# A change to a kernel

A Trainium2 kernel in Tile. Each change is traced through the code before it is run; then its result is given, and at the end why.

## The inputs

From the reference program:

~~~python
D_MODEL = 1024
BATCH = 1
SEQ = 512
DEPTH = 2
HEAD_DIM = 64
SWA_HEADS = 6
SWA_KV_HEADS = 2
SWA_GROUP = SWA_HEADS // SWA_KV_HEADS
SWA_WINDOW = 128
DIL_WINDOWS = (128, 512, 2048)
DIL_RATES = (1, 4, 16)
DIL_GROUPS = 3
DIL_HEADS_PER_GROUP = 2
DIL_HEADS = DIL_GROUPS * DIL_HEADS_PER_GROUP
MEM_HEADS = 4
MEM_LEN = 256
N_BUCKETS = 32
MAX_DISTANCE = 2048
SELF_HEADS = SWA_HEADS + DIL_HEADS
FFN_DIM = 2816
BLOCK = 128
N_BRANCH = 3
N_SANDWICH = 6
EPS = 1e-6
A_Q = SWA_HEADS * HEAD_DIM
A_KV = SWA_KV_HEADS * HEAD_DIM
B_W = DIL_HEADS * HEAD_DIM
C_W = MEM_HEADS * HEAD_DIM
P_IN = A_Q + 2 * A_KV + 3 * B_W + C_W
kernel_name = "hybrid_swa_dilated_memory_macaron_block"
_drawn_inputs = setup_inputs
def setup_inputs(seed: int = 0) -> dict:
    key = jax.random.key(seed)
    ks = jax.random.split(key, 20)
    f32 = jnp.float32
    def nrm(k, shape, fan_in):
        return jax.random.normal(k, shape, f32) * (fan_in ** -0.5)
    return {
        "x": jax.random.normal(ks[0], (BATCH, SEQ, D_MODEL), f32),
        "mem": jax.random.normal(ks[1], (BATCH, MEM_LEN, D_MODEL), f32),
        "rel_bias": 0.5 * jax.random.normal(ks[2], (N_BUCKETS, SELF_HEADS), f32),
        "norm_gain": 1.0 + 0.05 * jax.random.normal(ks[3], (DEPTH, N_SANDWICH, D_MODEL), f32),
        "mem_norm_gain": 1.0 + 0.05 * jax.random.normal(ks[4], (DEPTH, D_MODEL), f32),
        "w_ffn1_in": nrm(ks[5], (DEPTH, D_MODEL, 2 * FFN_DIM), D_MODEL),
        "w_ffn1_out": nrm(ks[6], (DEPTH, FFN_DIM, D_MODEL), FFN_DIM),
        "w_in": nrm(ks[7], (DEPTH, D_MODEL, P_IN), D_MODEL),
        "sinks": 0.5 * jax.random.normal(ks[8], (DEPTH, SWA_HEADS), f32),
        "w_mem_kv": nrm(ks[9], (DEPTH, D_MODEL, 2 * C_W), D_MODEL),
        "w_gate": nrm(ks[10], (DEPTH, D_MODEL, N_BRANCH * D_MODEL), D_MODEL),
        "b_gate": 0.01 * jax.random.normal(ks[11], (DEPTH, N_BRANCH, D_MODEL), f32),
        "w_br_a": nrm(ks[12], (DEPTH, A_Q, D_MODEL), A_Q),
        "w_br_b": nrm(ks[13], (DEPTH, B_W, D_MODEL), B_W),
        "w_br_c": nrm(ks[14], (DEPTH, C_W, D_MODEL), C_W),
        "w_o": nrm(ks[15], (DEPTH, D_MODEL, D_MODEL), D_MODEL),
        "w_ffn2_in": nrm(ks[16], (DEPTH, D_MODEL, 2 * FFN_DIM), D_MODEL),
        "w_ffn2_out": nrm(ks[17], (DEPTH, FFN_DIM, D_MODEL), FFN_DIM),
    }
def setup_inputs(seed=0):
    import zlib
    import numpy as np
    out = dict(_drawn_inputs(seed))
    spreads = {}
    factors = {'sinks': 5.46, 'b_gate': 8.0}
    for name, (base, spread) in spreads.items():
        noise = np.random.default_rng([zlib.crc32(name.encode()), seed]).standard_normal(out[name].shape)
        drawn = base * np.exp(spread * noise) if base else spread * noise
        out[name] = __import__('jax').numpy.asarray(drawn.astype(out[name].dtype))
    for name, factor in factors.items():
        out[name] = (out[name] * factor).astype(out[name].dtype)
    return out
~~~

## The kernel

This version passes the check below. Parts that the changes do not touch are left out, as marked.

~~~python
import heapq
from contextlib import ExitStack, contextmanager
import concourse.bass as bass
import concourse.tile as tile
from concourse import mybir
from concourse._compat import with_exitstack
F32 = mybir.dt.float32
F32R = mybir.dt.float32r
AF = mybir.ActivationFunctionType
ALU = mybir.AluOpType
PSUM = bass.MemoryType.PSUM
P = 128
S = 512
HF = 256
KD = 8
DEPTH = 2
EPS = 1e-6
N_BIG, N_RAW, N_WH, N_WL = 63, 7, 4, 4
AHEAD = 300
# ... lines 20 to 24 left out
N_OH = 1084
class Plan:
    ENGINES = ("tensor", "vector", "scalar", "gpsimd", "sync")
    class _Engine:
        def __init__(self, plan, name):
            self._plan, self._name = plan, name
        def __getattr__(self, op):
            return lambda *a, **k: self._plan._record(self._name, op, a, k)
    class _Pool:
        def __init__(self, plan, pool, bufs, turns):
            self.plan, self.pool, self.bufs, self.turns = plan, pool, bufs, turns
        def tile(self, shape, dtype, name, tag="t", bufs=None):
            kw = {} if bufs is None else {"bufs": bufs}
            t = self.pool.tile(shape, dtype, tag=tag, name=name, **kw)
            home = (self.pool.name if hasattr(self.pool, "name") else id(self.pool), tag)
            self.plan.home[t.tensor.name] = home
            self.plan.slots[home] = bufs or self.bufs
            self.plan.turns[home] = self.turns
            return t
    def __init__(self, tc, ctx):
# ... lines 45 to 51 stand in the diff
        kw = {"space": space} if space is not None else {}
        return Plan._Pool(self, self.ctx.enter_context(self.tc.tile_pool(name=name, bufs=bufs, **kw)), bufs, turns)
    @contextmanager
    def ranked(self, delta):
        at = self.rank
# ... lines 57 to 62 stand in the diff
        yield
        self.also = set()
    @staticmethod
    def _box(ap):
        dims = [tuple(d) for d in ap.ap]
# ... lines 68 to 76 left out
        for _, c in list(ap.ap)[1:]:
            n *= c
        return n
    def _record(self, engine, op, a, k):
# ... lines 81 to 87 left out
        preds, tiles = set(self.also), set()
        for group, write in ((ins, False), (outs, True)):
            for ap in group:
                if ap.tensor.name not in self.home:
                    continue
                name, p0, p1, f0, f1 = self._box(ap)
# ... lines 94 to 106 left out
        self.ops.append((engine, op, a, k, cost, preds, [t for t in tiles if t in self.home], self.rank))
# ... lines 108 to 131 left out
    def run(self):
# ... lines 133 to 136 left out
        uses, first, last = {}, {}, {}
        for i, (_, _, _, _, _, preds, tiles, rank) in enumerate(ops):
# ... lines 139 to 145 left out
        queue, place = {}, {}
# ... lines 147 to 185 left out
        while len(order) < n:
# ... lines 187 to 224 left out
            while events and events[0][0] <= now:
                _, kind, i = heapq.heappop(events)
# ... lines 227 to 243 left out
def trunk(ctx, tc, xT, memT, rel, gains, mgains, sinks, bgate, w1i, w1o, wz, wkv, wg, wbr, wo, w2i, w2o,
# ... lines 245 to 248 left out
    big = pool("big", N_BIG)
    raw = pool("raw", N_RAW, turns=True)
    whp = pool("whp", N_WH, turns=True)
    wlp = pool("wlp", N_WL, turns=True)
    scr = pool("scr", 10)
    sml = pool("sml", 4)
    mmp = pool("mmp", 4, PSUM, turns=True)
    scp = pool("scp", 2, PSUM, turns=True)
    ptp = pool("ptp", 1, PSUM, turns=True)
    op = pool("op", 1, PSUM, turns=True)
    dram = pool("dram", 1, bass.MemoryType.DRAM)
    def bank(pool_, name):
        return pool_.tile([P, 512], F32, tag="b", name=name)
# ... lines 262 to 269 stand in the diff
    nc.vector.memset(ones, 1.0)
    warm = const.tile([P, 1], F32, tag="warm", name="warm")
    nc.scalar.activation(warm, ones, AF.Silu)
    mhalf = const.tile([P, 8], F32, tag="mhalf", name="mhalf")
    nc.vector.memset(mhalf, -0.5)
    mg = const.tile([P, DEPTH * KD], F32, tag="mg", name="mg")
# ... lines 276 to 284 left out
    def gcol(l, n, f):
        c = (l * 6 + n) * KD + f
        return gt[:, c:c + 1]
    def parts2(r, n, nm):
        h = whp.tile([P, 1024], F32R, tag="wh", name="wh_" + nm)
        lo = wlp.tile([P, 1024], F32R, tag="wl", name="wl_" + nm)
        nc.scalar.copy(h[:, :n], r[:, :n])
        nc.vector.tensor_tensor(lo[:, :n], r[:, :n], h[:, :n].bitcast(F32), op=ALU.subtract)
        return h, lo
    def load(src, nm):
# ... lines 295 to 301 stand in the diff
                nc.sync.dma_start(r[:, :kk * n].rearrange("p (k n) -> p k n", n=n), src[:, k0:k0 + kk])
                h, lo = parts2(r, kk * n, f"{nm}_{k0}")
                res += [(h[:, k * n:(k + 1) * n], lo[:, k * n:(k + 1) * n]) for k in range(kk)]
        return res
    class Block:
        def __init__(self, src, c0, c, nm):
            self.src, self.c0, self.c, self.nm, self.raws = src, c0, c, nm, {}
        def raw(self, i, j):
            if (i, j) not in self.raws:
                n = self.c * 256
                r = raw.tile([P, 1024], F32, tag="raw", name=f"raw{i}{j}_{self.nm}")
                nc.sync.dma_start(r[:, :n], self.src[2 * i + j, :, self.c0 * 256:self.c0 * 256 + n])
                self.raws[i, j] = r
            return self.raws[i, j]
        def sum(self, a, b, op, nm):
            n = self.c * 256
            s = raw.tile([P, 1024], F32, tag="raw", name=f"{nm}_{self.nm}")
            nc.gpsimd.tensor_tensor(s[:, :n], a[:, :n], b[:, :n], op=op)
            return s
        def parts(self, r, nm):
            return parts2(r, self.c * 256, f"{nm}_{self.nm}")
    def at(w, p, b):
# ... lines 324 to 330 stand in the diff
        t1, t3, t2, t4 = ta[:, :HF], ta[:, HF:], tb[:, :HF], tb[:, HF:]
        nc.gpsimd.tensor_tensor(t1, b12, b11, op=ALU.subtract)
        nc.gpsimd.tensor_tensor(t2, b22, t1, op=ALU.subtract)
        nc.gpsimd.tensor_tensor(t3, b22, b12, op=ALU.subtract)
        nc.gpsimd.tensor_tensor(t4, b21, t2, op=ALU.subtract)
        f = {}
        def two(src, keys, n):
            h = big.tile([P, S], F32R, tag="b", name=f"fh_{keys[0]}{nm}")
            if n == HF:
                hh, hl = h[:, :HF], h[:, HF:]
            else:
                hh, hl = h, big.tile([P, S], F32R, tag="b", name=f"fl_{keys[0]}{nm}")
            nc.scalar.copy(hh, src)
# ... lines 344 to 351 stand in the diff
    def product(bk, w, pairs, key, first):
        for p, f in enumerate(pairs):
            for b in range(2):
                dst = bk[:, b * HF:(b + 1) * HF]
                wh, wl = at(w, p, b)
                xh, xl = f[key]
                end = p == len(pairs) - 1 and b == 1
                nc.tensor.matmul(dst, wh, xh, start=first and p == 0 and b == 0, stop=False, skip_group_check=not first)
# ... lines 360 to 366 stand in the diff
            w7 = blk.parts(s3, "s3")
            s1 = blk.sum(blk.raw(1, 0), blk.raw(1, 1), ALU.add, "s1")
            w5 = blk.parts(s1, "s1")
            s2 = blk.sum(s1, a11, ALU.subtract, "s2")
            w6 = blk.parts(s2, "s2")
            w2 = blk.parts(blk.raw(0, 1), "a12")
            w4 = blk.parts(blk.raw(1, 1), "a22")
            s4 = blk.sum(blk.raw(0, 1), s2, ALU.subtract, "s4")
            w3 = blk.parts(s4, "s4")
        A, D = bank(mmp, "A" + nm), bank(mmp, "D" + nm)
        C, B = bank(mmp, "C" + nm), bank(mmp, "B" + nm)
# ... lines 378 to 384 left out
        nc.vector.tensor_tensor(fg, fg, C, op=ALU.add)
# ... lines 386 to 394 left out
    def split(src, nm):
        h = big.tile([P, S], F32R, tag="b", name="h_" + nm)
        lo = big.tile([P, S], F32R, tag="b", name="l_" + nm)
        nc.scalar.copy(h, src)
        nc.vector.tensor_tensor(lo, src, h.bitcast(F32), op=ALU.subtract)
        return h, lo
    def mm3(dst, w, wc, x, tok, first, last):
        wh, wl = w
        xh, xl = x
        nc.tensor.matmul(dst, wh[:, wc], xh[:, tok], start=first, stop=False)
        nc.tensor.matmul(dst, wh[:, wc], xl[:, tok], start=False, stop=False)
        nc.tensor.matmul(dst, wl[:, wc], xh[:, tok], start=False, stop=last)
    ALL = slice(0, S)
    HALVES = (slice(0, HF), slice(HF, S))
    def cols(j):
        return slice(j * P, (j + 1) * P)
    def group(specs, xs, tok, kouter, nm):
        n = tok.stop - tok.start
        per = 512 // n if kouter else 1
        res = []
        for i in range(len(specs)):
            if i % per == 0:
                b = bank(mmp, f"{nm}{i}")
            res.append(b[:, i % per * n:(i % per + 1) * n])
        K = len(xs)
        if kouter:
            order = [(k, i) for k in range(K) for i in range(len(specs))]
        else:
            order = [(k, i) for i in range(len(specs)) for k in range(K)]
        for k, i in order:
            w, j = specs[i]
            mm3(res[i], w[k], cols(j), xs[k], tok, k == 0 and i % per == 0, k == K - 1 and i % per == per - 1)
        return res
    def rstd_cols(accs, n, nm):
        c = n // P
        st = bank(ptp, "st_" + nm)
        for i in range(c):
            for j, a in enumerate(accs):
                nc.tensor.matmul(st[:, i:i + 1], a[:, i * P:(i + 1) * P], ones, start=j == 0,
                                 stop=j == len(accs) - 1)
        v = sml.tile([P, 4], F32, tag="var", name="var_" + nm)
        nc.vector.tensor_scalar(v[:, :c], st[:, :c], 1.0 / (KD * P), EPS, op0=ALU.mult, op1=ALU.add)
# ... lines 437 to 570 stand in the diff
                nc.scalar.activation(s, A[:, :HF], AF.Silu)
                nc.vector.tensor_tensor(u[0][:, HALVES[0]], A[:, HF:], s, op=ALU.mult)
            def others(i, half, x, y):
                t = x if (i, half) == (1, 1) else big.tile([P, S], F32, tag="b", name="c")
                nc.vector.tensor_tensor(t, x, y, op=ALU.add)
                nc.scalar.activation(t[:, :HF], t[:, :HF], AF.Silu)
                nc.vector.tensor_tensor(u[i][:, HALVES[half]], t[:, :HF], t[:, HF:], op=ALU.mult)
            quarters(blk, h.pairs, f"{g}{nm}", c11, others)
            return u
        def take(s, key, src, first):
            if first:
                acc[s][key] = big.tile([P, S], F32, tag="b", name=f"{key}{s}{nm}")
# ... lines 583 to 585 left out
        def weights(blk, keys, have):
            res = {}
            for key in keys:
# ... lines 589 to 594 left out
                if key == "s4":
                    have["s4"] = blk.sum(blk.raw(0, 1), have["s2"], ALU.subtract, "s4")
                src = have[key] if key[0] == "s" else blk.raw(int(key[1]) - 1, int(key[2]) - 1)
                res[key] = blk.parts(src, key)
            return res
        def out_chunk(ci, pairs):
            c0, cn = CHUNKS[ci]
# ... lines 602 to 608 stand in the diff
                take(s, "E", A, first)
                product(D, w["s3"], pairs, "t3", True)
                take(s, "F", D, first)
                product(C, w["s1"], pairs, "t1", True)
                take(s, "F", C, False)
                product(B, w["s2"], pairs, "t2", True)
                take(s, "E", B, False)
                product(A, w["a12"], pairs, "b21", False)
                take(s, "A", A, first)
                product(D, w["a22"], pairs, "t4", False)
                take(s, "D", D, first)
                product(C, w["s4"], pairs, "b22", False)
# ... lines 621 to 632 stand in the diff
                product(A, w["a11"], pairs, "b11", True)
                take(s, "E", A, False)
                product(D, w["s3"], pairs, "t3", True)
                take(s, "F", D, False)
                product(B, w["s2"], pairs, "t2", True)
                take(s, "E", B, False)
                nc.vector.tensor_tensor(acc[s]["D"], acc[s]["D"], acc[s]["E"], op=ALU.add)
                for key in "FC":
                    nc.gpsimd.tensor_tensor(acc[s][key], acc[s][key], acc[s]["E"], op=ALU.add)
                product(A, w["a12"], pairs, "b21", False)
# ... lines 643 to 675 stand in the diff
                u = gated(g)
                pairs.append(combine(u[0], u[1], f"u{g}{nm}"))
                if g == 1 and aside is not None:
                    aside()
            if ci < len(CHUNKS) - 1:
                out_chunk(ci, pairs)
# ... lines 682 to 709 stand in the diff
        t = scr.tile([P, HF], F32, tag="s", name=f"mem{f}{nm}")
        nc.sync.dma_start(t, memT[f * P:(f + 1) * P, :])
        return t
# ... lines 713 to 719 stand in the diff
        nc.scalar.copy(Rm, b[:, :HF])
    def memory(l):
        hs = []
        with nc.ranked(-AHEAD):
            for f in range(KD):
                m = mem_tile(f, f"l{l}")
                t = big.tile([P, 2, HF], F32R, tag="b", name=f"mh{f}{l}")
# ... lines 727 to 731 left out
        kc = big.tile([P, 2, HF], F32, tag="b", name=f"kc{l}")
# ... lines 733 to 739 left out
        for j in range(2):
            p = b[:, j * HF:(j + 1) * HF]
            for k in range(KD):
                mm3(p, hs[k], cols(j), w[k], slice(0, HF), k == 0, k == KD - 1)
            nc.scalar.activation(vc[:, j], p, AF.Copy, scale=rm[:, j:j + 1])
        return kc, vc
    bt = dram.tile([5, P, S], F32, tag="bt", name="bt")
# ... lines 747 to 783 stand in the diff
            nc.sync.dma_start(t, bt[i])
            BT.append(t)
        def z_at(nme, half):
            rate = {"qb1": 4, "kb1": 4, "vb1": 4, "qb2": 16, "kb2": 16, "vb2": 16}.get(nme, 1)
            if nme not in Z:
                Z[nme] = big.tile([P, S], F32, tag="b", name=f"{nme}{nm}")
            if rate == 1:
                return Z[nme][:, HALVES[half]], lambda v: v
# ... lines 792 to 804 stand in the diff
                    o, v = z_at(names[2 * b], 0)
                    nc.scalar.copy(o, v(A[:, b * HF:(b + 1) * HF]))
            def others(i, half, x, y):
                for b in range(2):
                    o, v = z_at(names[2 * b + i], half)
                    c = slice(b * HF, (b + 1) * HF)
                    nc.vector.tensor_tensor(o, v(x[:, c]), v(y[:, c]), op=ALU.add)
            quarters(Block(wz[l, u], 0, 4, f"z{u}{nm}"), h.pairs, f"z{u}{nm}", c11, others)
# ... lines 813 to 819 left out
        def soft(nblk, src, bias, scol, name):
            mx = sml.tile([P, 4], F32, tag="mx", name="mx" + name, bufs=6)
            for i, (sp, w) in enumerate(src):
                if bias is not None:
                    s = scr.tile([P, 256], F32, tag="s", name="s" + name)
                    nc.vector.tensor_tensor_reduce(out=s[:, :w], in0=sp, in1=bias[:, bias.shape[1] - w:],
                                                   scale=1.0, scalar=-3e38, op0=ALU.add, op1=ALU.max,
# ... lines 827 to 830 left out
            nm_ = sml.tile([P, 4], F32, tag="nm", name="nm" + name, bufs=6)
# ... lines 832 to 856 left out
        def parts(g):
            return slice(64 * g, 64 * g + 64), slice(64 - 64 * g, 128 - 64 * g)
# ... lines 859 to 959 left out
        def attend_dil(V):
# ... lines 961 to 993 left out
            lo = sml.tile([P, 4, 2], F32, tag="lo", name="lo" + nm)
# ... lines 995 to 1007 left out
            for gi in range(3):
# ... lines 1009 to 1011 left out
                    lhs = sml.tile([P, 2, 64], F32, tag="fl", name=f"fl{gi}{i}{nm}")
# ... lines 1013 to 1015 left out
                ob = big.tile([P, S], F32, tag="b", name=f"obn{gi}{nm}")
                rate = (1, 4, 16)[gi]
                if rate == 1:
                    nc.vector.tensor_tensor(ob, t, b, op=ALU.mult)
                else:
                    nc.vector.tensor_tensor(ob.rearrange("p (i r) -> p r i", r=rate),
                                            t.rearrange("p (r i) -> p r i", r=rate),
# ... lines 1023 to 1031 stand in the diff
        z_group(3, ["vb1", "qb2", "kb2", "vb2"])
        vb = [token_major(f"vb{i}") for i in range(3)]
        attend_dil(vb)
        last_exp = [i for i, o in enumerate(nc.ops) if o[1] == "activation" and o[2][2] == AF.Exp]
        G, M = {}, []
        order = [("a", 0), ("a", 1), ("a", 2), ("b", 0), ("b", 1), ("b", 2), ("c", 0), ("c", 1)]
        spans = {0: (0, 3), 1: (3, 6), 2: (6, 8)}
        def gates(u):
            blocks = [divmod(2 * u + b, 3) for b in range(2)]
# ... lines 1041 to 1062 left out
        def merge(fp):
            w = load(wbr[l, fp], f"br{fp}{nm}")
            for j in range(2):
                f = 2 * fp + j
                acc = None
                for br in (2, 0, 1):
# ... lines 1069 to 1072 left out
                    if acc is None:
                        acc = t
                    else:
                        nc.gpsimd.tensor_tensor(acc, acc, t, op=ALU.add)
                M.append(acc)
        for u in range(6):
            gates(u)
# ... lines 1080 to 1111 stand in the diff
          450, 609, 825, 1117, 1513]
def _constants():
    import numpy as np
    p = np.arange(P)[:, None]
    x = np.arange(P)[None, :]
    cs = np.zeros((P, C_N), np.float32)
    cs[:, C_ID:C_ID + P] = p == x
# ... lines 1119 to 1126 left out
    oh = np.zeros((33, N_OH), np.float32)
# ... lines 1128 to 1136 left out
def kernel(**inputs):
# ... lines 1138 to 1141 left out
    L = DEPTH
    cs, oh = _constants()
# ... lines 1144 to 1152 left out
    wi = a["w_in"].reshape(L, 8, P, 2048)
    qa = wi[..., :384].reshape(L, 8, P, 2, 3, 64).transpose(0, 1, 2, 4, 3, 5).reshape(L, 8, P, 3, P)
    rest = wi[..., 384:].reshape(L, 8, P, 13, P)
    ka, va, qb, kb, vb, qc = (rest[:, :, :, i:j] for i, j in ((0, 1), (1, 2), (2, 5), (5, 8), (8, 11), (11, 13)))
    order = [qc, qa, ka, va, qb[:, :, :, 0:1], kb[:, :, :, 0:1], vb[:, :, :, 0:1], qb[:, :, :, 1:2],
             kb[:, :, :, 1:2], vb[:, :, :, 1:2], qb[:, :, :, 2:3], kb[:, :, :, 2:3], vb[:, :, :, 2:3]]
    wz = quarters(np.concatenate(order, axis=3), 4)
# ... lines 1160 to 1183 left out
    for name, v in arrays.items():
        v = np.ascontiguousarray(v)
        ins[f"in_{name}"] = v
        args.append(nc.dram_tensor(f"in_{name}", v.shape, mybir.dt.from_np(v.dtype), kind="ExternalInput").ap())
    args.append(nc.dram_tensor("out_xT", (1024, S), F32, kind="ExternalOutput").ap())
# ... lines 1189 to 1192 left out
~~~

## The check

Each version is built for the chip and then run in the instruction-level simulator with its race detector on. The run must end, and the outputs must be finite and agree with the reference within bounds. A version can fail by a data race, a semaphore race, a deadlock, NaN or inf, wrong values, a read of memory that it has not written, or a refusal by the build. The simulator fills memory that was never written with NaN and refuses most reads of bytes that still belong to an earlier tile. Tile gives a tile its slot at its first write; tiles of one tag take their slots in the order in which the code first writes them, while other ready work may be reordered; a deadlock over slots is found when the kernel is built. The race detector takes semaphore waits and drains, with what follows from them, as order. Queue order serves between TensorE's matmuls and transposes, except in the row-tile case below; on another engine it does not order a compute instruction's write after an earlier compute instruction's read, whatever the distance. It also counts as data races, when nothing orders them, two engines on one PSUM bank and 32-partition quadrant, reads included; two matmuls from different row tiles of one tiling mode into one bank and quadrant; and two Pool instructions in which different Q7 cores both read or both write the same 16 partitions, the cores being counted from each operand's start partition. A wait on an engine's compute instruction covers its earlier compute instructions. Most reads of SBUF or PSUM bytes last written under another tensor's name are refused, padding included.

## Change 1, to the kernel above

~~~diff
--- before.py
+++ after.py
@@ -45,7 +45,7 @@
         self.tc, self.ctx = tc, ctx
         self.ops, self.hist = [], {}
         self.home, self.slots, self.turns = {}, {}, {}
-        self.rank, self.also = 0, set()
+        self.rank, self.low, self.also = 0, -1 << 30, set()
         for e in self.ENGINES:
             setattr(self, e, Plan._Engine(self, e))
     def pool(self, name, bufs, space=None, turns=False):
@@ -57,6 +57,12 @@
         self.rank = at + delta
         yield
         self.rank = at
+    @contextmanager
+    def ahead(self, delta):
+        at = self.rank
+        self.rank = max(at + delta, self.low)
+        yield
+        self.low, self.rank = self.rank, at
     @contextmanager
     def behind(self, ops):
         self.also = set(ops)
@@ -262,8 +268,15 @@
     gt = const.tile([P, DEPTH * 6 * KD], F32, tag="gt", name="gt")
     with nc.ranked(-2 * AHEAD):
         nc.sync.dma_start(gt, gains)
-    X = [None] * KD
-    spilled = [xT[f * P:(f + 1) * P, :] for f in range(KD)]
+    X = [[None] * 4 for _ in range(2)]
+    def granule(dr, half, m):
+        v = dr.rearrange("(s b i p) n -> s i p b n", s=2, b=2, i=2, p=P)
+        return v[m // 2, m % 2][:, :, half * HF:(half + 1) * HF]
+    def blocks(t):
+        return t.rearrange("p (b n) -> p b n", n=HF)
+    spilled = [[(granule(xT, half, m), True) for m in range(4)] for half in range(2)]
+    def place(f):
+        return 2 * (f // 4) + f % 2, slice(f % 4 // 2 * HF, f % 4 // 2 * HF + HF)
     cs = const.tile([P, C_N], F32, tag="cs", name="cs")
     ident = cs[:, C_ID:C_ID + P]
     ones = const.tile([P, 1], F32, tag="ones", name="ones")
@@ -295,7 +308,7 @@
         kt, n = src.shape[1:]
         step = 1024 // n
         res = []
-        with nc.ranked(-AHEAD):
+        with nc.ahead(-AHEAD):
             for k0 in range(0, kt, step):
                 kk = min(step, kt - k0)
                 r = raw.tile([P, 1024], F32, tag="raw", name=f"raw_{nm}_{k0}")
@@ -324,7 +337,7 @@
         c = slice((2 * p + b) * P, (2 * p + b + 1) * P)
         return w[0][:, c], w[1][:, c]
     FACTORS = ("b11", "b21", "b22", "t1", "t2", "t3", "t4")
-    def combine(u0, u1, nm):
+    def combine(u0, u1, nm, own=True):
         b11, b12, b21, b22 = u0[:, :HF], u0[:, HF:], u1[:, :HF], u1[:, HF:]
         ta = big.tile([P, S], F32, tag="b", name="ta_" + nm)
         tb = big.tile([P, S], F32, tag="b", name="tb_" + nm)
@@ -344,8 +357,9 @@
             nc.vector.tensor_tensor(hl, src, hh.bitcast(F32), op=ALU.subtract)
             for i, key in enumerate(keys):
                 f[key] = (hh[:, i * HF:(i + 1) * HF], hl[:, i * HF:(i + 1) * HF])
-        two(u0[:, :HF], ["b11"], HF)
-        two(u1, ["b21", "b22"], S)
+        if own:
+            two(u0[:, :HF], ["b11"], HF)
+            two(u1, ["b21", "b22"], S)
         two(ta, ["t1", "t3"], S)
         two(tb, ["t2", "t4"], S)
         return f
@@ -360,7 +374,7 @@
                 nc.tensor.matmul(dst, wh, xl, start=False, stop=False, skip_group_check=not first)
                 nc.tensor.matmul(dst, wl, xh, start=False, stop=end, skip_group_check=not first)
     def quarters(blk, pairs, nm, c11, others):
-        with nc.ranked(-AHEAD):
+        with nc.ahead(-AHEAD):
             a11 = blk.raw(0, 0)
             w1 = blk.parts(a11, "a11")
             s3 = blk.sum(a11, blk.raw(1, 0), ALU.subtract, "s3")
@@ -437,134 +451,151 @@
         r = sml.tile([P, 4], F32, tag="rstd", name="rstd_" + nm)
         nc.gpsimd.tensor_tensor(r[:, :c], v[:, :c], mhalf[:, :c], op=ALU.pow)
         return r
-    def rows(colv, c, nm):
-        b = bank(scp, "row_" + nm)
+    def rows(colv, c, nm, pool_=scp):
+        b = bank(pool_, "row_" + nm)
         for i in range(c):
             nc.tensor.matmul(b[:, i * P:(i + 1) * P], colv[:, i:i + 1].to_broadcast([P, P]), ident,
                              start=True, stop=True)
         return b
-    def square(src, nm):
-        q = scr.tile([P, HF], F32, tag="s", name="sq_" + nm)
-        nc.scalar.activation(q, src, AF.Square)
-        return q
-    def load_x(halves=False):
-        for f in range(KD):
-            X[f] = big.tile([P, S], F32, tag="b", name=f"x{f}")
-            for tok in (HALVES if halves else (ALL,)):
-                nc.sync.dma_start(X[f][:, tok], spilled[f][:, tok])
-    def spill(nm):
-        for f in range(KD):
-            t = dram.tile([P, S], F32, tag=f"xs{f}{nm}", name=f"xs{f}{nm}")
-            nc.sync.dma_start(t, X[f])
-            spilled[f] = t
-    def sumsq(acc, src, nm, eng=None):
-        q = square(src, nm)
-        if acc is not None:
-            (eng or nc.gpsimd).tensor_tensor(q, acc, q, op=ALU.add)
-        return q
+    def load_x(half):
+        for m in range(4):
+            X[half][m] = big.tile([P, S], F32, tag="b", name=f"x{half}{m}")
+            src, is_input = spilled[half][m]
+            nc.sync.dma_start(blocks(X[half][m]) if is_input else X[half][m], src)
+    def spill(half, nm):
+        for m in range(4):
+            t = dram.tile([P, S], F32, tag=f"xs{half}{m}{nm}", name=f"xs{half}{m}{nm}")
+            nc.sync.dma_start(t, X[half][m])
+            spilled[half][m] = (t, False)
+    def stat(tiles, nm, pool_):
+        q = []
+        for t in tiles:
+            q.append(big.tile([P, S], F32, tag="b", name="sq" + nm))
+            nc.scalar.activation(q[-1], t, AF.Square)
+            if len(q) == 2 or len(q) == 3:
+                nc.gpsimd.tensor_tensor(q[0], q[0], q[-1], op=ALU.add)
+        nc.vector.tensor_tensor(q[0], q[0], q[3], op=ALU.add)
+        return rows(rstd_cols([q[0][:, :HF], q[0][:, HF:]], HF, nm), 2, nm, pool_)
     class Hs:
-        pass
-    def new_h(nm):
-        h = Hs()
-        h.t = [(big.tile([P, S], F32R, tag="b", name=f"hh{k}_{nm}"),
-                big.tile([P, S], F32R, tag="b", name=f"hl{k}_{nm}")) for k in range(KD)]
-        h.R = big.tile([P, S], F32, tag="b", name="R_" + nm)
+        def __init__(self, nm):
+            self.nm = nm
+            self.u, self.hi, self.lo = {}, {}, {}
+        def parts(self, k, half):
+            m, c = place(k)
+            key = m // 2, half, m % 2
+            return self.hi[key][:, c], self.lo[key][:, c]
+        def half(self, half, R, l, n):
+            for m in range(4):
+                key = m // 2, half, m % 2
+                nm = f"{m}{half}{self.nm}"
+                u = self.u[key] = big.tile([P, S], F32, tag="b", name="hn" + nm)
+                hi = self.hi[key] = big.tile([P, S], F32R, tag="b", name="hh" + nm)
+                lo = self.lo[key] = big.tile([P, S], F32R, tag="b", name="hl" + nm)
+                for b in range(2):
+                    c = slice(b * HF, b * HF + HF)
+                    f = m // 2 * 4 + 2 * b + m % 2
+                    nc.vector.scalar_tensor_tensor(u[:, c], X[half][m][:, c], gcol(l, n, f), R[:, :HF], op0=ALU.mult, op1=ALU.mult)
+                nc.scalar.copy(hi, u)
+                nc.vector.tensor_tensor(lo, u, hi.bitcast(F32), op=ALU.subtract)
+        def finish(self):
+            self.pairs = [None] * 4
+            for i in range(2):
+                b11, b12, b21, b22 = (self.u[key + (i,)] for key in ((0, 0), (0, 1), (1, 0), (1, 1)))
+                t = {x: big.tile([P, S], F32, tag="b", name=f"{x}{i}{self.nm}") for x in ("t1", "t2", "t3", "t4")}
+                nc.gpsimd.tensor_tensor(t["t1"], b12, b11, op=ALU.subtract)
+                nc.gpsimd.tensor_tensor(t["t3"], b22, b12, op=ALU.subtract)
+                nc.gpsimd.tensor_tensor(t["t2"], b22, t["t1"], op=ALU.subtract)
+                nc.gpsimd.tensor_tensor(t["t4"], b21, t["t2"], op=ALU.subtract)
+                for p in (i, 2 + i):
+                    self.pairs[p] = dict(b11=self.parts(p, 0), b21=self.parts(p + 4, 0), b22=self.parts(p + 4, 1))
+                for x in ("t3", "t1", "t2", "t4"):
+                    hi = big.tile([P, S], F32R, tag="b", name=f"fh{x}{i}{self.nm}")
+                    lo = big.tile([P, S], F32R, tag="b", name=f"fl{x}{i}{self.nm}")
+                    nc.scalar.copy(hi, t[x])
+                    nc.vector.tensor_tensor(lo, t[x], hi.bitcast(F32), op=ALU.subtract)
+                    for p in (i, 2 + i):
+                        c = place(p)[1]
+                        self.pairs[p][x] = (hi[:, c], lo[:, c])
+    def next_h(l, n, nm, update, blk, first=None, filler=None):
+        h = Hs(nm)
+        for half in range(2):
+            if update is not None:
+                update(half)
+            h.half(half, stat(X[half], f"q{half}{nm}", op), l, n)
+            if update is not None:
+                spill(half, nm)
+            if half == 0:
+                if filler is not None:
+                    h.extra = filler()
+                h.w = (first or direct_weights)(blk)
+        h.finish()
         return h
-    def pre_tile(h, f, tok, l, n):
-        hh, hl = h.t[f]
-        g = gcol(l, n, f)
-        nc.scalar.activation(hh[:, tok], X[f][:, tok], AF.Copy, scale=g)
-        nc.vector.scalar_tensor_tensor(hl[:, tok], X[f][:, tok], g, hh[:, tok].bitcast(F32),
-                                       op0=ALU.mult, op1=ALU.subtract)
-    def pre_stat(h, tok, nm):
-        acc = None
-        for f in range(KD):
-            acc = sumsq(acc, X[f][:, tok], nm)
-        b = rows(rstd_cols([acc], HF, nm), 2, nm)
-        nc.scalar.copy(h.R[:, tok], b[:, :HF])
-    def factors(h, l, n, nm):
-        h.pairs = []
-        for p in range(4):
-            u = []
+    def direct_weights(blk, delta=0):
+        with nc.ahead(delta or -100):
             for j in range(2):
-                k = p + 4 * j
-                t = big.tile([P, S], F32, tag="b", name=f"hn{k}{nm}")
-                nc.vector.scalar_tensor_tensor(t, X[k], gcol(l, n, k), h.R, op0=ALU.mult, op1=ALU.mult)
-                u.append(t)
-            h.pairs.append(combine(u[0], u[1], f"h{p}{nm}"))
-    def next_h(l, n, nm, update):
-        h = new_h(nm)
-        for tok in HALVES:
-            for f in range(KD):
-                update(f, tok)
-                pre_tile(h, f, tok, l, n)
-        for i, tok in enumerate(HALVES):
-            pre_stat(h, tok, f"q{i}{nm}")
-        factors(h, l, n, nm)
-        spill(nm)
-        return h
-    def post_tile(y, b, f, tok, l, n, side=None):
-        t = scr.tile([P, HF], F32, tag="s", name="upd")
-        nc.vector.scalar_tensor_tensor(t, y, gcol(l, n, f), b[:, :HF], op0=ALU.mult, op1=ALU.mult)
-        (side or nc.vector).tensor_tensor(X[f][:, tok], X[f][:, tok], t, op=ALU.add)
+                for i in range(2):
+                    blk.raw(i, j)
+        with nc.ahead(delta):
+            return {(i, j): blk.parts(blk.raw(i, j), f"a{i}{j}") for j in range(2) for i in range(2)}
+    def post_half(y, R, half, l, n):
+        for m in range(4):
+            t = big.tile([P, S], F32, tag="b", name="upd")
+            for b in range(2):
+                c = slice(b * HF, b * HF + HF)
+                f = m // 2 * 4 + 2 * b + m % 2
+                nc.vector.scalar_tensor_tensor(t[:, c], y(half, m)[:, c], gcol(l, n, f), R[:, :HF], op0=ALU.mult, op1=ALU.mult)
+            nc.vector.tensor_tensor(X[half][m], X[half][m], t, op=ALU.add)
     def finish_stage(y, rs, l, n, nxt, nm):
         if nxt is not None:
-            def update(f, tok):
-                i = HALVES.index(tok)
-                post_tile(y(f, i), rs[i], f, tok, l, n)
-            return next_h(nxt[0], nxt[1], nm, update)
-        for i, tok in enumerate(HALVES):
-            for f in range(KD):
-                post_tile(y(f, i), rs[i], f, tok, l, n, nc.gpsimd if f % 2 else None)
-                nc.sync.dma_start(out[f * P:(f + 1) * P, tok], X[f][:, tok])
-    def direct(h, blk, nm, evict, start=None):
+            return next_h(nxt[0], nxt[1], nm, lambda half: post_half(y, rs[half], half, l, n), *nxt[2:])
+        for half in range(2):
+            post_half(y, rs[half], half, l, n)
+            for m in range(4):
+                nc.sync.dma_start(granule(out, half, m), blocks(X[half][m]))
+    def first_weights(blk):
         w = {}
-        with nc.ranked(-AHEAD):
-            for j in range(2):
-                if start is None:
-                    for i in range(2):
-                        w[i, j] = blk.parts(blk.raw(i, j), f"a{i}{j}")
-                else:
-                    for i in range(2):
-                        w[i, j] = (whp.tile([P, 1024], F32R, tag="wh", name=f"wh{i}{j}_{nm}"),
-                                   wlp.tile([P, 1024], F32R, tag="wl", name=f"wl{i}{j}_{nm}"))
-                        blk.raws[i, j] = raw.tile([P, 1024], F32, tag="raw", name=f"raw{i}{j}_{nm}")
-                    for q in range(2):
-                        for i in range(2):
-                            c = slice(q * S, q * S + S)
-                            r, (wh, wl) = blk.raws[i, j], w[i, j]
-                            nc.sync.dma_start(r[:, c], blk.src[2 * i + j, :, c])
-                            nc.scalar.copy(wh[:, c], r[:, c])
-                            nc.vector.tensor_tensor(wl[:, c], r[:, c], wh[:, c].bitcast(F32), op=ALU.subtract)
-                            start(4 * j + 2 * q + i)
+        for j in range(2):
+            for i in range(2):
+                w[i, j] = (whp.tile([P, 1024], F32R, tag="wh", name=f"wh{i}{j}_{blk.nm}"),
+                           wlp.tile([P, 1024], F32R, tag="wl", name=f"wl{i}{j}_{blk.nm}"))
+                blk.raws[i, j] = raw.tile([P, 1024], F32, tag="raw", name=f"raw{i}{j}_{blk.nm}")
+            for q in range(2):
+                for i in range(2):
+                    c = slice(q * S, q * S + S)
+                    r, (wh, wl) = blk.raws[i, j], w[i, j]
+                    with nc.ahead(-AHEAD):
+                        nc.sync.dma_start(r[:, c], blk.src[2 * i + j, :, c])
+                    with nc.ahead(0):
+                        nc.scalar.copy(wh[:, c], r[:, c])
+                        nc.vector.tensor_tensor(wl[:, c], r[:, c], wh[:, c].bitcast(F32), op=ALU.subtract)
+            if j == 0:
+                load_x(1)
+        return w
+    def direct(h, w, nm, evict):
         for t, tok in enumerate(HALVES):
             banks = [bank(mmp, f"{nm}{t}{b}") for b in range(2)]
             for k in range(KD):
                 for b in range(2):
                     for i in range(2):
                         wh, wl = at(w[i, k // 4], k % 4, b)
-                        xh, xl = h.t[k]
+                        xh, xl = h.parts(k, t)
                         dst = banks[b][:, i * HF:(i + 1) * HF]
-                        nc.tensor.matmul(dst, wh, xh[:, tok], start=k == 0 and i == 0, stop=False)
-                        nc.tensor.matmul(dst, wh, xl[:, tok], start=False, stop=False)
-                        nc.tensor.matmul(dst, wl, xh[:, tok], start=False, stop=k == KD - 1 and i == 1)
-            evict(tok, banks)
-    def ffn(l, h, wi, wout, n_post, nxt, nm, aside=None, start=None):
+                        nc.tensor.matmul(dst, wh, xh, start=k == 0 and i == 0, stop=False)
+                        nc.tensor.matmul(dst, wh, xl, start=False, stop=False)
+                        nc.tensor.matmul(dst, wl, xh, start=False, stop=k == KD - 1 and i == 1)
+            evict(t, banks)
+    def ffn(l, h, wi, wout, n_post, nxt, nm, aside=None):
         acc = [{} for _ in range(2)]
         def gated(g):
             u = [big.tile([P, S], F32, tag="b", name=f"u{g}{i}{nm}") for i in range(2)]
-            blk = Block(wi[l, g], 0, 4, f"i{g}{nm}")
-            if g == 0:
-                def evict(tok, banks):
-                    R = h.R[:, tok]
+            blk = Block(wi[l, g], 0, 4, f"i{g}{nm}") if g else None
+            if g < 2:
+                def evict(half, banks):
                     s = big.tile([P, 2, HF], F32, tag="b", name="s")
-                    nc.vector.tensor_tensor(s, banks[0].rearrange("p (i n) -> p i n", n=HF),
-                                            R[:, None, :].to_broadcast([P, 2, HF]), op=ALU.mult)
-                    nc.scalar.activation(s, s, AF.Silu)
-                    nc.gpsimd.tensor_tensor(s, s, R[:, None, :].to_broadcast([P, 2, HF]), op=ALU.mult)
+                    nc.scalar.activation(s, blocks(banks[0]), AF.Silu)
                     for i in range(2):
-                        nc.vector.tensor_tensor(u[i][:, tok], banks[1][:, i * HF:(i + 1) * HF], s[:, i], op=ALU.mult)
-                direct(h, blk, f"d{nm}", evict, start)
+                        nc.vector.tensor_tensor(u[i][:, HALVES[half]], banks[1][:, i * HF:(i + 1) * HF], s[:, i], op=ALU.mult)
+                direct(h, h.w if g == 0 else direct_weights(blk, -AHEAD), f"d{g}{nm}", evict)
                 return u
             def c11(A):
                 s = scr.tile([P, HF], F32, tag="s", name="silu")
@@ -602,7 +633,7 @@
             first = ci == 0
             for s in range(2):
                 blk = Block(wout[l, s], c0, cn, f"o{ci}{s}{nm}")
-                with nc.ranked(-AHEAD):
+                with nc.ahead(-AHEAD):
                     w = weights(blk, ("a11", "s3", "s1", "s2", "a12", "a22", "s4"), {})
                 A, D, C, B = (bank(mmp, f"{x}{ci}{s}{nm}") for x in "ADCB")
                 product(A, w["a11"], pairs, "b11", True)
@@ -621,12 +652,14 @@
                 take(s, "C", C, first)
         def out_last(ci, pairs):
             c0, cn = CHUNKS[ci]
-            load_x_ahead()
+            with nc.ranked(-AHEAD):
+                load_x(0)
+                load_x(1)
             blks, have, Cs = [], [{}, {}], []
             for s in range(2):
                 blk = Block(wout[l, s], c0, cn, f"o{ci}{s}{nm}")
                 blks.append(blk)
-                with nc.ranked(-AHEAD):
+                with nc.ahead(-AHEAD):
                     w = weights(blk, ("a11", "s3", "s2", "a12", "a22"), have[s])
                     have[s]["s4"] = blk.sum(blk.raw(0, 1), have[s]["s2"], ALU.subtract, "s4")
                 A, D, B = (bank(mmp, f"{x}{ci}{s}{nm}") for x in "ADB")
@@ -643,33 +676,19 @@
                 take(s, "A", A, False)
                 product(D, w["a22"], pairs, "t4", False)
                 take(s, "D", D, False)
-            rs = [stat("AD", 0)]
+            rs = [stat([acc[s][x] for s in range(2) for x in "AD"], f"p0{nm}", scp)]
             for s in range(2):
-                with nc.ranked(-AHEAD):
+                with nc.ahead(-AHEAD):
                     w = {k: blks[s].parts(have[s][k], k) for k in ("s1", "s4")}
                 C = bank(mmp, f"C{ci}{s}{nm}")
                 product(C, w["s1"], pairs, "t1", True)
                 take(s, "F", C, False)
                 product(C, w["s4"], pairs, "b22", False)
                 take(s, "C", C, False)
-            rs.append(stat("CF", 1))
+            rs.append(stat([acc[s][x] for s in range(2) for x in "FC"], f"p1{nm}", scp))
             return rs
-        def load_x_ahead():
-            with nc.ranked(-AHEAD):
-                load_x()
-        def stat(keys, half):
-            q = None
-            for n, (key, s) in enumerate((k, s) for s in range(2) for k in keys):
-                t = big.tile([P, S], F32, tag="b", name=f"sq{key}{s}{nm}")
-                nc.scalar.activation(t, acc[s][key], AF.Square)
-                if q is None:
-                    q = t
-                else:
-                    (nc.vector if n == 3 else nc.gpsimd).tensor_tensor(q, q, t, op=ALU.add)
-            return rows(rstd_cols([q[:, :HF], q[:, HF:]], HF, f"p{half}{nm}"), 2, f"p{half}{nm}")
-        def y(f, half):
-            s, b, i = f // 4, f // 2 % 2, f % 2
-            return acc[s][(("A", "C"), ("D", "F"))[i][half]][:, b * HF:(b + 1) * HF]
+        def y(half, m):
+            return acc[m // 2][(("A", "C"), ("D", "F"))[m % 2][half]]
         for ci, (g0, gn) in enumerate(CHUNKS):
             pairs = []
             for g in range(g0, g0 + gn):
@@ -682,28 +701,10 @@
             else:
                 rs = out_last(ci, pairs)
         return finish_stage(y, rs, l, n_post, nxt, nm)
-    h = new_h("s")
     with nc.ranked(-2 * AHEAD):
-        for f in range(KD):
-            X[f] = big.tile([P, S], F32, tag="b", name=f"x{f}")
-        for f in range(4):
-            nc.sync.dma_start(X[f][:, HALVES[0]], spilled[f][:, HALVES[0]])
-    def start(i):
-        if i == 0:
-            for f in range(4, KD):
-                nc.sync.dma_start(X[f][:, HALVES[0]], spilled[f][:, HALVES[0]])
-        if i == 4:
-            nc.sync.dma_start(cs, cst)
-        if i == 7:
-            for f in range(KD):
-                nc.sync.dma_start(X[f][:, HALVES[1]], spilled[f][:, HALVES[1]])
-        pre_tile(h, i, HALVES[0], 0, 0)
-        if i == 7:
-            pre_stat(h, HALVES[0], "s0")
-            for f in range(KD):
-                pre_tile(h, f, HALVES[1], 0, 0)
-            pre_stat(h, HALVES[1], "s1")
-            factors(h, 0, 0, "s")
+        load_x(0)
+        nc.sync.dma_start(cs, cst)
+    h = next_h(0, 0, "s", None, Block(w1i[0, 0], 0, 4, "i0A0"), first_weights)
     Rm = const.tile([P, HF], F32, tag="Rm", name="Rm")
     rm = const.tile([P, 2], F32, tag="rm", name="rm")
     def mem_tile(f, nm):
@@ -713,7 +714,12 @@
     def mem_norm():
         acc = None
         for f in range(KD):
-            acc = sumsq(acc, mem_tile(f, "n"), "m")
+            t = mem_tile(f, "n")
+            q = scr.tile([P, HF], F32, tag="s", name="sq_m")
+            nc.scalar.activation(q, t, AF.Square)
+            if acc is not None:
+                nc.gpsimd.tensor_tensor(q, acc, q, op=ALU.add)
+            acc = q
         r = rstd_cols([acc], HF, "m")
         nc.vector.tensor_copy(rm, r[:, :2])
         b = rows(r, 2, "m")
@@ -747,37 +753,37 @@
     def tables():
         tb = scr.tile([33, 12], F32, tag="tb", name="tb", bufs=1)
         nc.vector.memset(tb, 1.0)
-        nc.gpsimd.dma_start(tb[:32], rel)
+        nc.sync.dma_start(tb[:32], rel)
         vec = dram.tile([12, 384], F32, tag="vec", name="vec")
         for i, (o, n, h0, nh) in enumerate(((O_A, NA, 0, 6), (O_B0, NA, 6, 2), (O_B1, NB1, 8, 2),
                                             (O_B2, NB2, 10, 2))):
             oh = big.tile([P, S], F32, tag="b", name=f"oh{i}")
-            nc.gpsimd.dma_start(oh[:33, :n], oneh[:, o:o + n])
+            nc.sync.dma_start(oh[:33, :n], oneh[:, o:o + n])
             p = bank(scp, f"vec{i}")
             nc.tensor.matmul(p[:nh, :n], tb[:, h0:h0 + nh], oh[:33, :n], start=True, stop=True)
             v = big.tile([P, S], F32, tag="b", name=f"vec{i}")
             nc.vector.tensor_copy(v[:nh, :n], p[:nh, :n])
-            nc.gpsimd.dma_start(vec[h0:h0 + nh, :n], v[:nh, :n])
+            nc.sync.dma_start(vec[h0:h0 + nh, :n], v[:nh, :n])
         for hd in range(12):
             w = 256 if hd < 8 else P
             bf = big.tile([P, S], F32, tag="b", name=f"bf{hd}")
             if hd < 10:
                 src = bass.AP(tensor=vec.tensor, offset=vec.offset + hd * 384, ap=[[1, P], [1, w]])
-                nc.gpsimd.dma_start(bf[:, :w], src)
+                nc.sync.dma_start(bf[:, :w], src)
             else:
                 nc.vector.memset(bf[:, :w], NEG)
                 src = bass.AP(tensor=vec.tensor, offset=vec.offset + hd * 384, ap=[[1, 32], [1, 32]])
                 for q in range(4):
-                    nc.gpsimd.dma_start(bf[32 * q:32 * q + 32, 32 * (3 - q):32 * (4 - q)], src)
+                    nc.sync.dma_start(bf[32 * q:32 * q + 32, 32 * (3 - q):32 * (4 - q)], src)
             p = bank(scp, f"b{hd}")
             nc.tensor.matmul(p[:, :w], cs[:, C_J:C_J + P], bf[:, :w], start=True, stop=True)
             t = scr.tile([P, 256], F32, tag="s", name=f"bias{hd}")
             nc.scalar.copy(t[:, :w], p[:, :w])
             pair, at = (hd % 3, hd // 3 * 256) if hd < 6 else (3, (hd - 6) * 256) if hd < 8 else (4, (hd - 8) * P)
-            nc.gpsimd.dma_start(bt[pair, :, at:at + w], t[:, :w])
+            nc.sync.dma_start(bt[pair, :, at:at + w], t[:, :w])
     def mix(l, h, nm):
         Z = {}
-        kc, VC = memory(l)
+        kc, VC = h.extra
         BT = []
         for i in range(5):
             t = big.tile([P, S], F32, tag="b", name=f"bias{i}{nm}")
@@ -792,13 +798,14 @@
             n = HF // rate
             return (Z[nme].rearrange("p (r i) -> p r i", r=rate)[:, :, half * n:(half + 1) * n],
                     lambda v: v.rearrange("p (i r) -> p r i", r=rate))
-        def z_first(names):
-            def evict(tok, banks):
+        def z_direct(u, names):
+            def evict(half, banks):
                 for b in range(2):
                     for i in range(2):
-                        o, v = z_at(names[2 * b + i], HALVES.index(tok))
-                        nc.vector.tensor_tensor(o, v(banks[b][:, i * HF:(i + 1) * HF]), v(h.R[:, tok]), op=ALU.mult)
-            direct(h, Block(wz[l, 0], 0, 4, f"z0{nm}"), f"z0{nm}", evict)
+                        o, v = z_at(names[2 * b + i], half)
+                        nc.scalar.copy(o, v(banks[b][:, i * HF:(i + 1) * HF]))
+            w = direct_weights(Block(wz[l, u], 0, 4, f"z{u}{nm}"), -AHEAD) if u else h.w
+            direct(h, w, f"z{u}{nm}", evict)
         def z_group(u, names):
             def c11(A):
                 for b in range(2):
@@ -1023,9 +1030,9 @@
                                             b.rearrange("p (i r) -> p r i", r=rate), op=ALU.mult)
                 OT["b", gi] = split(ob, f"ob{gi}{nm}")
         KC = [stack_k(kc[:, j], HF, f"c{j}{nm}") for j in range(2)]
-        z_first(["qc0", "qc1", "qa0", "qa1"])
+        z_direct(0, ["qc0", "qc1", "qa0", "qa1"])
         attend_mem()
-        z_group(1, ["qa2", "ka", "va", "qb0"])
+        z_direct(1, ["qa2", "ka", "va", "qb0"])
         va = token_major("va")
         attend_swa(va)
         z_group(2, ["kb0", "vb0", "qb1", "kb1"])
@@ -1080,32 +1087,33 @@
             for fp in {1: (0,), 2: (1,), 4: (2,), 5: (3,)}.get(u, ()):
                 merge(fp)
         MH = [split(m, f"m{f}{nm}") for f, m in enumerate(M)]
-        Y = [big.tile([P, S], F32, tag="b", name=f"ym{f}{nm}") for f in range(KD)]
-        def finish(f, tok, p):
-            nc.scalar.copy(Y[f][:, tok], p)
-        accs = [None, None]
+        Y = [[big.tile([P, S], F32, tag="b", name=f"ym{half}{m}{nm}") for m in range(4)] for half in range(2)]
         w = load(wo[l, 0], f"wo0{nm}")
         for j, p in enumerate(group([(w, j) for j in range(4)], MH, ALL, False, f"yo{nm}")):
-            finish(j, ALL, p)
-            for i, tok in enumerate(HALVES):
-                accs[i] = sumsq(accs[i], Y[j][:, tok], nm)
+            m, c = place(j)
+            for half in range(2):
+                nc.scalar.copy(Y[half][m][:, c], p[:, HALVES[half]])
         w = load(wo[l, 1], f"wo1{nm}")
         with nc.ranked(-AHEAD):
-            load_x()
+            load_x(0)
+            load_x(1)
         rs = []
-        for i, tok in enumerate(HALVES):
-            for j, p in enumerate(group([(w, j) for j in range(4)], MH, tok, False, f"y{i}{nm}")):
-                finish(4 + j, tok, p)
-                accs[i] = sumsq(accs[i], Y[4 + j][:, tok], nm, nc.vector if j == 3 else None)
-            rs.append(rows(rstd_cols([accs[i]], HF, f"p{i}{nm}"), 2, f"p{i}{nm}"))
-        return finish_stage(lambda f, i: Y[f][:, HALVES[i]], rs, l, 3, (l, 4), "w" + nm)
+        for half, tok in enumerate(HALVES):
+            for i in range(2):
+                b = bank(mmp, f"y{half}{i}{nm}")
+                for j in (i, 2 + i):
+                    for k in range(KD):
+                        mm3(b[:, place(j)[1]], w[k], cols(j), MH[k], tok, k == 0, k == KD - 1)
+                nc.scalar.copy(Y[half][2 + i], b)
+            rs.append(stat(Y[half], f"p{half}{nm}", scp))
+        return finish_stage(lambda half, m: Y[half][m], rs, l, 3, (l, 4, Block(w2i[l, 0], 0, 4, f"i0B{l}")), "w" + nm)
     def aside():
         mem_norm()
         tables()
     for l in range(DEPTH):
-        h = ffn(l, h, w1i, w1o, 1, (l, 2), f"A{l}", aside if l == 0 else None, start if l == 0 else None)
+        h = ffn(l, h, w1i, w1o, 1, (l, 2, Block(wz[l, 0], 0, 4, f"z0M{l}"), None, lambda l=l: memory(l)), f"A{l}", aside if l == 0 else None)
         h = mix(l, h, f"M{l}")
-        nxt = (l + 1, 0) if l + 1 < DEPTH else None
+        nxt = (l + 1, 0, Block(w1i[l + 1, 0], 0, 4, f"i0A{l + 1}")) if l + 1 < DEPTH else None
         h = ffn(l, h, w2i, w2o, 5, nxt, f"B{l}")
     nc.run()
 _EDGES = [0, 1, 2, 3, 4, 5, 6, 7, 8, 9, 10, 11, 12, 13, 14, 15, 16, 22, 30, 40, 54, 73, 99, 134, 182, 246, 332,
~~~

### Trace

1. The hunks in order.
   - `Plan` gains `low` and `ahead`.
   - `X` becomes 2×4 tiles of [128,512], with `granule`, `blocks`, `place`.
   - `load` and `quarters` use `ahead`; `combine` gains `own=True`.
   - `rows` takes a pool. `load_x`, `spill`, `stat`, `Hs`, `next_h`, `direct_weights`, `post_half`, `first_weights` and `direct` are rewritten; the norm row goes to `op`.
   - `ffn` runs group 1 through `direct`; `out_last` and `y` follow the new layout.
   - The start-up is replaced; `mem_norm` has its squares inlined; `tables` moves its DMAs to sync; `mix` takes `h.extra` and uses `z_direct` twice; the `wo` tail fills `Y[half][m]`; the `ffn` and `nxt` arguments change.

2. Layout. `granule` splits rows as `(s b i p)`, so f = 4s+2b+i, and takes `v[m // 2, m % 2]`, which is s, i. Its shape is [128,2,256], matching `blocks(X[half][m])`. `place(f)` gives m = 2(f//4)+f%2 and column block f%4//2. For f=0: m 0, columns 0:256. For f=5: m 3, 0:256. For f=7: m 3, 256:512. In `half`, `f = m // 2 * 4 + 2 * b + m % 2` inverts this: m=3, b=1 gives 7. Input, gain column, spill and final store agree. Spills copy whole tiles and come back with `is_input` False, so no rearrangement is applied twice.

3. Is X written before it is read? At start `load_x(0)` and the `cs` DMA precede `next_h`. Half 0 reads only X[0]. `first_weights` calls `load_x(1)` after j=0, inside the half 0 trip, so X[1] is written before half 1. There `update` is None, so nothing is spilled and `spilled` still names xT. Later, `out_last` or the mix tail loads both halves before `finish_stage`. The DRAM tags carry half, m and stage, so none is reused across stages. This closes.

4. `stat`, by trips: t0 only squares; t1 adds q1 into q0; t2 adds q2; t3 adds nothing in the loop; the Vector line then adds `q[3]`. All four tiles are summed once. `rstd_cols` receives two 256-column halves: for each of c=2 columns, j=0 starts and j=1 accumulates. That totals 8×128 = 1024 features, matching `1.0 / (KD * P)`. The start of column 1 clears the bank's bits, but column 0 is complete and its data remain, as the Trainium skill's PSUM page states. `rows` writes 256 columns and readers take `R[:, :HF]`.

5. Legality of the R operand. `scalar_tensor_tensor(u[:, c], X..., gcol, R[:, :HF])` has one tensor input in PSUM and a pointer scalar in SBUF; the skill's PSUM page allows one PSUM tensor input. `post_half` has the same form. GpSimd operands are all SBUF tiles: `q`, the `t` tiles. Legal.

6. Can the PSUM pools deadlock? Both `rs` rows stay in `scp` (2 banks) until `post_half(1)`. Between them `stat` inside `next_h` uses `ptp` and `op`, so no third `scp` bank is asked for there. `op`'s half 0 row is read out by `half(0)` before the half 1 row needs the single slot. The filler `memory(l)` also lies there; its bank lines are left out. If it took `scp`, its first bank could follow `update(0)`, which frees one slot. The visible lines show no cycle.

7. Weight slots: `h.w` holds all four wh and wl tiles from `next_h` until `direct`. Does anything ask for a fifth before then? The filler, with its weight loads, comes before `h.w` in the code. After it come half 1, `finish`, then `gated(0)` or, in mix, the BT loads, `stack_k` and `z_direct(0)`; none printed calls `parts2`. Group 1's four tiles come after group 0's matmuls, which depend on nothing later. Raw tiles: four of seven in `first_weights`. `ahead` moves the rank by its delta but keeps it at least where the previous `ahead` block ended, keeping turn order steady; dependences are recorded separately.

8. Big slots. The new h keeps 16 hi/lo tiles and 16 factor tiles, 32. The old one kept 16 hi/lo, one R and 4×7 factors, 45. During `next_h` there are 8 acc, 8 X, up to 24 u/hi/lo, 4 squares, an update tile and memory's 8+2: about 55 against 63, falling as half 0's acc and X die before the `t` and `fh` tiles arrive. No pressure above the old one appears.

9. The factors. For i, b11, b12, b21, b22 are `u[(0,0,i)]`, `(0,1,i)`, `(1,0,i)`, `(1,1,i)`: feature half by token half, as in `combine`. The four subtractions match. Pair p=i uses columns 0:256 and p=2+i uses 256:512, through `place(p)[1]`; `parts(p + 4, ...)` gives m=2+i. Every key that `product` asks for is set, and everything is normalised now.

10. `direct` and its evictions. h now contains R, so dropping the R multiplications is consistent: silu(bank0)·bank1, with `banks[b]` column block i and u[i] token half. Group 1 gives what `quarters` gave. Activation reads bank 0 and Vector bank 1, separate banks. `z_direct` uses `names[2 * b + i]`, as `z_group` does, and both its name lists have rate 1.

11. The `wo` tail. For i=0, j is 0 then 2, in columns 0:256 then 256:512 of one bank. The start at j=2 clears bits only after j=0's 24 matmuls have finished adding, so the data stand. `Y[half][2 + i]` is f=4+j. The first half comes from four full banks, j=0..3, and both token halves are copied. All eight Y tiles are written before their `stat` reads.

12. Remaining edits. `tables` on sync keeps the same operands; Tile tracks memset before DMA. `*nxt[2:]` maps to blk, first=None and the filler; the other callers pass blk only. `kc, VC = h.extra` is set only on the mix path, where the filler exists, and `aside` has filled `Rm` earlier. The gates lines are left out; nothing printed there reads `h.R` or `h.t`.

13. The riskiest access is `rs[1]` in `scp` living across the filler and the half 0 work. It closes on `stat(X[half], ..., op)`, which keeps the new norm rows out of `scp`. The layout arithmetic agrees everywhere it is printed. A pass is forecast, with residual risk in slot scheduling and left-out lines.

Verdict before the run: it passes the check (chance of passing: 80 in 100).

### Result

The version passed the check. It also gave the right result on a Trainium2 chip.

## Why change 1 passed

A near version read memory that it had not written, or went out of bounds:

~~~text
RuntimeError: Attempt to read data for sbuf tensor cs_91 (id: 7) accessed memory that's uninitialized
~~~

From that version to this one:

~~~diff
--- before.py
+++ after.py
@@ -570,5 +570,4 @@
                         nc.vector.tensor_tensor(wl[:, c], r[:, c], wh[:, c].bitcast(F32), op=ALU.subtract)
             if j == 0:
-                nc.sync.dma_start(cs, cst)
                 load_x(1)
         return w
@@ -705,4 +704,5 @@
     with nc.ranked(-2 * AHEAD):
         load_x(0)
+        nc.sync.dma_start(cs, cst)
     h = next_h(0, 0, "s", None, Block(w1i[0, 0], 0, 4, "i0A0"), first_weights)
     Rm = const.tile([P, HF], F32, tag="Rm", name="Rm")
~~~

The place that could most easily have broken is the first read of `cs`. In `next_h`, the half 0 trip calls `stat(X[half], ..., op)` before it calls `(first or direct_weights)(blk)`. `stat` ends in `rows`, whose matmul takes `ident`, a slice of `cs`. So `cs` must be filled before `next_h` reaches its first `stat`.

The line that keeps this right is `nc.sync.dma_start(cs, cst)`, placed after `load_x(0)` and ahead of `h = next_h(0, 0, "s", ...)`. The recorded dependence then runs from the DMA to the matmul.

The near version had that line inside `first_weights`, under `if j == 0:`. That function runs after the half 0 `stat`, so the matmul that reads `ident` was written earlier than the write of `cs`, and no write preceded it. The message names `cs_91` as the uninitialized tensor, which fits; that the reader is this `rows` matmul is likely, since the message does not name the instruction.

The rule comes from the check and the message: for most reads, this matmul's included, a tile must be written before the read. The order of the calls comes from the code.

The trace in hindsight. The forecast was right, but the trace never tested the deciding access. Step 3 says "`load_x(0)` and the `cs` DMA precede `next_h`", which is true and enough, yet uses it only for X; it does not name `ident` in `rows` as the first reader.

Step 8's "about 55" is the right sum of its own list, 8+8+24+4+1+10 = 55, and covers the time before `finish`; `finish` then adds 8 `t` and 16 factor tiles, and the deaths it relies on were not counted tile by tile. The build's acceptance settles the slot doubts of steps 6 to 8.

Step 13 calls `rs[1]` in `scp` the riskiest access; the near run points to `cs`. Steps 6 and 12 leaned on left-out lines. Step 6 is also wrong that both `rs` rows stay in `scp` until `post_half(1)`: `rs[0]` is last read in `post_half(0)`, as its own later words about `update(0)` freeing one slot imply.

To carry over. When start-up code is restructured so that a helper now runs a norm before another helper, check that each constant tile that the norm reads, such as an identity slice, is loaded ahead of the first call.
